# A change to a kernel

A Trainium2 kernel in Tile. Each change is traced through the code before it is run; then its result is given, and at the end why.

## The inputs

From the reference program:

~~~python
D_MODEL = 1024
BATCH = 1
SEQ = 256
DEPTH = 2
GRID_W = 64
CTX_LEN = 256
EPS = 1e-6
ROPE_BASE = 10000.0
ATTN_BLOCK = 128
A_HEADS = 4
A_DK = 128
A_DV = 128
A_WIDTH = A_HEADS * A_DK
HGRN_CHUNK = 16
B_HEADS = 4
B_HALF = 64
B_DV = 2 * B_HALF
B_WIDTH = B_HEADS * B_DV
EVEN_IN = 5 * A_WIDTH + 3 * B_WIDTH
C_HEADS = 16
C_KV_HEADS = 4
C_HEAD_DIM = 64
C_WINDOW = 128
ODD_IN = (C_HEADS + 2 * C_KV_HEADS) * C_HEAD_DIM
N_EXPERTS = 16
N_GROUPS = 4
EXPERTS_PER_GROUP = N_EXPERTS // N_GROUPS
TOP_K = 2
D_EXPERT = 1024
MOE_BLOCK = 128
N_EVEN = (DEPTH + 1) // 2
N_ODD = DEPTH // 2
F32 = jnp.float32
DEPTH_2 = 1
F_GROUP_W = 128
F_WIDTH = D_MODEL // 2
F_GROUPS = F_WIDTH // F_GROUP_W
D_INNER = (3 * D_MODEL) // 2
SSD_HEAD_DIM = 64
SSD_HEADS = D_INNER // SSD_HEAD_DIM
SSD_GROUPS = 4
D_STATE = 128
CONV_W = 3
CHUNK = 128
CONV_CH = D_INNER + 2 * SSD_GROUPS * D_STATE
N_BRANCH = 2
P_IN = F_WIDTH + D_INNER + CONV_CH + 2 * SSD_HEADS + N_BRANCH * D_MODEL
EC_FACTOR = 2
def setup_inputs(seed=0):
    out = dict(first_inputs(seed))
    for name, value in second_inputs(seed + 1).items():
        if name != "x":
            out[name + "_2"] = value
    return out
def setup_inputs(seed=0):
    import zlib
    import numpy as np
    out = dict(_drawn_inputs(seed))
    spreads = {}
    factors = {'hgrn_lb_logits': 3.872,
     'hgrn_onorm_g': 3.215,
     'swa_sink': 8.0,
     'norm_ffn_post_2': 4.029,
     'd_skip_2': 2.953}
    for name, (base, spread) in spreads.items():
        noise = np.random.default_rng([zlib.crc32(name.encode()), seed]).standard_normal(out[name].shape)
        drawn = base * np.exp(spread * noise) if base else spread * noise
        out[name] = __import__('jax').numpy.asarray(drawn.astype(out[name].dtype))
    for name, factor in factors.items():
        out[name] = (out[name] * factor).astype(out[name].dtype)
    return out
~~~

## The kernel

This version passes the check below. Parts that the changes do not touch are left out, as marked.

~~~python
import math
from contextlib import ExitStack
import concourse.bass as bass
import concourse.tile as tile
from concourse import mybir
F = mybir.dt.float32
FR = mybir.dt.float32r
BF = mybir.dt.bfloat16
I32 = mybir.dt.int32
U8 = mybir.dt.uint8
AF = mybir.ActivationFunctionType
OP = mybir.AluOpType
AX = mybir.AxisListType
D = 1024
KT = 8
# ... lines 16 to 18 left out
        self.off, self.n, self.parts = {}, 0, []
    def add(self, name, a):
        a = a.reshape(128, -1)
        self.off[name] = (self.n, a.shape[1])
        self.n += a.shape[1]
        self.parts.append(a)
    def array(self):
        import numpy as np
        return np.ascontiguousarray(np.concatenate(self.parts, axis=1).astype(np.float32, copy=False))
def pack_params(inp):
# ... lines 29 to 32 left out
    def rep(v):
        v = np.asarray(v).reshape(1, -1)
        return np.broadcast_to(v, (128, v.shape[1]))
# ... lines 36 to 65 left out
def pack_consts():
    import numpy as np
    f = np.float32
    i = np.arange(128)
    p = Pack()
    p.add("id", np.eye(128))
# ... lines 72 to 79 left out
    t = np.arange(256)
    inv = (f(1.0) / (f(10000.0) ** (np.arange(0, 32, 2, dtype=f) / f(32)))).astype(f)
# ... lines 82 to 91 left out
    q = np.arange(256)
# ... lines 93 to 104 left out
    p.add("sln", (-np.sin(th) * s).reshape(2, 128, 256).transpose(1, 0, 2))
    p.add("e24", (i[:, None] % 32 == np.arange(24)[None, :]) & (i[:, None] < 96))
    p.add("stk", ((i[:, None] % 32) == np.arange(16)[None, :]))
    p.add("grp", i[:, None] == 32 * np.arange(4)[None, :])
    p.add("e16", np.broadcast_to(np.arange(16), (128, 16)))
    p.add("d4", np.broadcast_to(4 - np.arange(4), (128, 4)))
    lane = i[:, None] + 128 * np.arange(4)[None, :]
# ... lines 112 to 118 stand in the diff
    out = {}
    for part, names in CONST_PARTS.items():
        q = Pack()
        for n in names:
            o, w = p.off[n]
            i = list(p.off).index(n)
            q.add(n, p.parts[i])
        out[part] = q
    return out
CONST_PARTS = {
    "con": ["id", "e24", "trif", "trib", "stk", "grp", "e16", "d4", "lane", "slot32"],
    "tmp": ["mnegf", "mnegb", "band", "tris"],
    "iota": ["iota"],
# ... lines 132 to 138 stand in the diff
    i = np.arange(128)
    m = np.zeros((128, 7, 128), np.float32)
    for l in range(7):
        h = 1 << l
        m[:, l] = (i[:, None] // (2 * h) == i[None, :] // (2 * h)) & (i[:, None] // h != i[None, :] // h)
    return m.reshape(128, 896)
# ... lines 145 to 150 left out
class Weights:
    def __init__(self, tiles, per):
        self.tiles, self.per = tiles, per
    def __call__(self, k, i, j):
        return self.tiles[k // self.per][:, k % self.per, i:j]
class Ahead:
    def __init__(self, k, W, seq):
        self.k, self.W, self.seq, self.w, self.next = k, W, list(seq), {}, None
    def prepare(self):
        self.next = None
        if self.seq and self.seq[0]:
# ... lines 162 to 164 left out
            self.next = self.k.parts(self.w[c0], m)
    def take(self, h, n):
        while self.seq[0] is None:
            self.seq.pop(0)
        if self.next is None:
# ... lines 170 to 174 left out
class K:
    def __init__(self, tc, A, poff, coff, probe, stop):
        self.tc, self.nc, self.A = tc, tc.nc, A
# ... lines 178 to 184 left out
    def C(self, name):
        if name == "ones":
            return self.ones
        for part, off in self.coff.items():
            if name in off:
                o, n = off[name]
                return self.cons[part][:, o:o + n]
    def load_const(self, part, tile, eng=None):
        n = sum(w for _, w in self.coff[part].values())
        (eng or self.nc.scalar).dma_start(tile[:, :n], self.A[part])
        self.cons[part] = tile
    def ps(self, n=512, name="ps"):
        t = self.psum.tile([128, 512], F, name="ps")
        return t[:, :n] if n != 512 else t
    def phase(self, n4, n3, n2, nw=0, keep=False):
        self.end_phase(keep)
        self.nphase += 1
        pool = lambda on, w, n, side: on.enter_context(
            self.tc.tile_pool(name=f"work{w}_{self.nphase}", bufs=n, side=side))
# ... lines 204 to 231 left out
    def u4(self, name="u4"):
        return self.big[1024].tile([128, 1024], F, tag="u4", name=name)
    def u3(self, name="u3"):
        return self.big[768].tile([128, 768], F, tag="u3", name=name)
    def u2(self, name="u2"):
        return self.big[512].tile([128, 512], F, tag="u2", name=name)
    def x4(self, name="x"):
        return self.xp.tile([128, 1024], F, tag="x", name=name)
    def sm(self, n, dt=F, name="sm"):
        w = 32 if n <= 32 else 64 if n <= 64 else 128
        return self.smalls[w].tile([128, n], dt, tag=f"s{w}", name=name)
    def keep(self, n, name, dt=F):
        return self.const.tile([128, n], dt, name=name)
    def mm(self, out, lhsT, rhs, start, stop):
        self.nc.tensor.matmul(out, lhsT, rhs, start=start, stop=stop)
    def tr(self, out, in_):
        self.nc.tensor.transpose(out, in_, self.C("id"))
    def copy(self, out, in_, eng=None):
        if eng is None:
            self.flip ^= 1
            eng = "v" if self.flip else "s"
        if eng == "v":
            self.nc.vector.tensor_copy(out, in_)
        else:
            self.nc.scalar.activation(out, in_, AF.Copy)
    def ts(self, out, a, s1, s2=None, op0=OP.mult, op1=None):
        if s2 is None:
            self.nc.vector.tensor_scalar(out, a, s1, None, op0=op0)
        else:
            self.nc.vector.tensor_scalar(out, a, s1, s2, op0=op0, op1=op1 or OP.add)
    def tt(self, out, a, b, op):
        self.nc.vector.tensor_tensor(out, a, b, op=op)
    def mul(self, out, a, b):
        self.tt(out, a, b, OP.mult)
    def add(self, out, a, b):
        self.tt(out, a, b, OP.add)
    def stt(self, out, a, s, b, op0, op1):
        self.nc.vector.scalar_tensor_tensor(out, a, s, b, op0=op0, op1=op1)
    def act(self, out, in_, f, **kw):
        self.nc.scalar.activation(out, in_, f, **kw)
# ... lines 272 to 276 left out
        tiles = []
# ... lines 278 to 284 left out
        tiles = []
# ... lines 286 to 323 left out
    def square(self, acc, views, j, nt, scale=None, eng=None):
# ... lines 325 to 335 left out
        for b in range(n // 128):
            self.nc.tensor.matmul(acc[32 * b:32 * b + 32, 0:128], self.C("ones")[:, 0:32],
                                  s[:, b * 128:(b + 1) * 128], start=(j == 0), stop=(j == nt - 1),
                                  tile_position=(0, 32 * b))
# ... lines 340 to 347 left out
    def rms_steps(self, cols, width, acc=None):
        n = sum(t.shape[-1] for t in cols[0])
        if acc is None:
            acc = self.ps(128)
# ... lines 352 to 366 left out
        self.act(t, c, AF.Exp, scale=-1.0)
        self.ts(t, t, 1.0, op0=OP.add)
# ... lines 369 to 372 left out
        for _ in self.gemv_steps(*a):
            pass
    def gemv_steps(self, src, cs, bias, modT, chunks):
        for n in chunks:
            w = self.wcols(src, n * 512)
            pg = self.ps(128)
            for kt in range(KT):
                for g in range(4):
                    self.nc.tensor.matmul(pg[32 * g:32 * g + 32, :], cs[:, kt, :],
                                          w(kt, g * 128, (g + 1) * 128),
                                          start=(kt == 0), stop=(kt == KT - 1),
                                          tile_position=(0, 32 * g))
# ... lines 385 to 404 left out
        for kt in range(KT):
# ... lines 406 to 415 left out
    def stat_add(self, st, h, b, v):
# ... lines 417 to 422 left out
        if i == 1:
            for j in range(2):
                x = self.u2("xT").rearrange("p (k n) -> p k n", k=2)
                self.copy(x, st["tp"][j])
                for k in range(2):
                    m = 4 * h + 2 * j + k
                    g = 32 * (m % 4)
                    self.nc.tensor.matmul(st["raw"][g:g + 32, 256 * q:256 * q + 256], st["ra"][:, q, m, :], x[:, k],
                                          start=(m < 4 and q == 0), stop=(m >= 4), tile_position=(0, g),
                                          skip_group_check=True)
    def logits(self, st):
        nb = 2 * st["n"]
        r = self.token_rms(st["s"])
        kr = self.keep(nb, "rtok")
# ... lines 437 to 449 left out
    def token_squares(self, v, scale=1.0):
# ... lines 451 to 469 left out
    def normed(self, X, diag, a, c, out):
        for m in range(KT):
# ... lines 472 to 474 left out
            hi, lo, v = out(m)
# ... lines 476 to 481 left out
    def pieces(self, t, n):
        return [t[:, 1024 // n * j:1024 // n * (j + 1)] for j in range(n)]
# ... lines 484 to 489 left out
    def shift_rows(self, S, i, t=None):
# ... lines 491 to 494 left out
    def normmod(self, parts, A, S, rp=None):
# ... lines 496 to 498 left out
        per = 1024 // n
# ... lines 500 to 509 left out
    def first_norm(self, parts, cs, mod):
        acc = self.ps(128)
# ... lines 512 to 521 left out
        A = self.keep(16, "a0").rearrange("p (k i) -> p k i", i=2)
        h = [[], []]
        for half in range(2):
# ... lines 525 to 530 left out
            for j in (4 * half, 4 * half + 2):
# ... lines 532 to 539 left out
                hi, lo = (self.u4(n).rearrange("p (k n) -> p k n", k=2) for n in ("hh", "hl"))
# ... lines 541 to 566 left out
        live = [s if isinstance(s, tuple) else (s, 1) for s in streams]
# ... lines 568 to 581 left out
    def even(self, hT, fill):
# ... lines 583 to 587 left out
        first = {"fwd": 512, "bwd": 1024, "q": 0, "v": 1536, "aq": 2560, "ak": 3072, "av": 3584, "g": 2048}
# ... lines 589 to 679 left out
        on = self.keep(1, "on_half")
# ... lines 681 to 809 left out
        acc = self.ps(128)
# ... lines 811 to 841 left out
        mx, sm = self.sm(2), self.sm(2)
# ... lines 843 to 864 left out
        at = self.u2("at")
# ... lines 866 to 933 left out
    def route_steps(self, p, nb, l, after_counts=None):
# ... lines 935 to 938 left out
        self.act(aff, p, AF.Exp, scale=-1.0)
        self.ts(aff, aff, 1.0, op0=OP.add)
# ... lines 941 to 973 left out
        self.oh = (oh1, oh2)
        out = self.keep(6 * nb, f"rt{l}").rearrange("p (j b) -> p j b", j=6)
        e16 = self.C("e16").unsqueeze(1).to_broadcast([128, nb, 16])
        for k, oh in enumerate((oh1, oh2)):
            self.total(oh, pre, nb, out[:, 2 + k])
        def rest():
# ... lines 980 to 982 left out
            ws = self.sm(nb)
# ... lines 984 to 987 left out
    def moe0(self, X, htok, srow, kr, lg, modT):
        nc, A = self.nc, self.A
        self.load_const("iota", self.u2("ciota"))
        h2d = self.dram.tile([640, 1024], F, name="h2d")
# ... lines 992 to 1012 left out
        e, r, wt = rt[:, 0:2], rt[:, 2:4], rt[:, 4:6]
# ... lines 1014 to 1034 left out
        self.ts(ov, r, 127.5, op0=OP.is_gt)
        Wg, Wu, Wd = A["moe_w_gate"][0], A["moe_w_up"][0], A["moe_w_down"][0]
        w = self.wrows(Wg[0])
        ready = [self.wparts(w, kt) for kt in range(READY)]
        def add(b, f, t):
            if b % 2 == 0:
                self.shift_rows(modT[:, 40:48, :], b // 2, t)
            self.mul(f, f, t)
            self.add(X[b], X[b], f)
        self.overflow(0, 512, 128, rt, cnt, ov, lambda: h2d, add)
        last = 15 * 128
        pos = self.keep(8, "pos0").rearrange("p (k b) -> p k b", k=2)
# ... lines 1047 to 1049 left out
        self.ts(posi, pos, float(last), op0=OP.min)
# ... lines 1051 to 1055 left out
        xT = self.t8(xg[0])
# ... lines 1057 to 1072 left out
        ys, held = {}, []
# ... lines 1074 to 1080 left out
        def weights():
            self.ring2_end()
            held.extend(self.wtile(2, 1024) for _ in range(3))
            p = self.ps()
            for b in range(4):
                o, u = self.sm(128), self.sm(128)
                self.ts(o, iota, pos[:, 0, b:b + 1], wt[:, 0, b:b + 1], OP.is_equal, OP.mult)
                self.ts(u, iota, pos[:, 1, b:b + 1], wt[:, 1, b:b + 1], OP.is_equal, OP.mult)
                self.add(o, o, u)
                self.tr(p[:, b * 128:(b + 1) * 128], o)
            self.copy(held[2][:, 1, 0:512], p, "s")
        py, nxt = None, {}
        for x in range(16):
# ... lines 1094 to 1105 left out
            if x < 15:
                xT = nxt["x"]
# ... lines 1108 to 1139 left out
    def overflow(self, l, T, C, rt, cnt, ov, store_h, add):
        nc, tc, A = self.nc, self.tc, self.A
# ... lines 1142 to 1148 left out
        with tc.If(most > C):
            h2d = store_h()
# ... lines 1151 to 1157 left out
            ow = self.dram.tile([ns + 1024, 1], F, name=f"ow{l}")
# ... lines 1159 to 1166 left out
            tgt, tr = v(self.sm(2 * nb)), v(self.sm(2 * nb))
# ... lines 1168 to 1177 left out
            for k in range(2):
                for b in range(nb):
                    at = bass.IndirectOffsetOnAxis(ap=ti[:, k, b:b + 1], axis=0)
                    nc.gpsimd.indirect_dma_start(out=otok, out_offset=at, in_=tki[:, b:b + 1], in_offset=None)
                    at = bass.IndirectOffsetOnAxis(ap=ti[:, k, b:b + 1], axis=0)
                    nc.gpsimd.indirect_dma_start(out=ow, out_offset=at, in_=rt[:, 4 + k, b:b + 1], in_offset=None)
            Wg, Wu, Wd = A["moe_w_gate"][l], A["moe_w_up"][l], A["moe_w_down"][l]
            ix, wx = self.keep(1, f"ix{l}", I32), self.keep(1, f"wx{l}")
            xg, hT = self.u4("xgo"), self.u4("hTo").rearrange("p (k n) -> p k n", k=8)
            xT = self.u4("xTo").rearrange("p (k n) -> p k n", k=8)
            wb = [self.u4("wo") for _ in range(2)]
            pb = [self.ps() for _ in range(4)]
            with tc.For_i(0, 16) as e:
                ne = nc.values_load(ci[0:1, bass.ds(e, 1)], min_val=0, max_val=T)
                for r in range(NB):
                    with tc.If(ne > C + 128 * r):
                        s0 = e * (NB * 128) + r * 128
# ... lines 1195 to 1225 left out
    def split(self, w, hi, lo):
        self.act(hi.bitcast(FR), w, AF.Copy)
        self.tt(lo.bitcast(FR), w, hi, OP.subtract)
    def halves(self, views, name):
        n = views[0].shape[-1]
        per, new = (3, self.u3) if len(views) == 12 else (1024 // n, self.u4)
        hs, ls = [], []
        for j in range(0, len(views), per):
            hi, lo = new(name + "h"), new(name + "l")
# ... lines 1235 to 1240 left out
    def parts(self, w, m):
        hi, lo = (self.u4(t).rearrange("p (k n) -> p k n", k=8) for t in ("hi", "lo"))
# ... lines 1243 to 1245 left out
    def proj3s(self, hl, h, n):
        hi, lo = hl
        p = self.ps(n)
        for kt in range(KT):
# ... lines 1250 to 1252 left out
    def rows_product(self, src, nk, x):
        acc = [self.ps() for _ in range(4)]
        for k in range(nk):
# ... lines 1256 to 1258 left out
            hi, lo = self.u4("hi"), self.u4("lo")
# ... lines 1260 to 1268 left out
    def rows_product_tok(self, src, nk, x):
        acc = [[self.ps(), self.ps()] for _ in range(2)]
        for k in range(nk):
# ... lines 1272 to 1274 left out
            hi, lo = self.u4("hi"), self.u4("lo")
# ... lines 1276 to 1283 left out
    def t8(self, x):
        hi, lo = (self.u4(n).rearrange("p (k n) -> p k n", k=8) for n in ("xh", "xl"))
# ... lines 1286 to 1292 left out
    def wparts(self, w, kt):
        hi, lo = self.u4("hi"), self.u4("lo")
        self.split(w(kt, 0, 1024), hi, lo)
        return hi, lo
    def product(self, x, w, inside={}, ready=()):
        p = [self.ps() for _ in range(2)]
        for kt in range(KT):
            hi, lo = ready[kt] if kt < len(ready) else self.wparts(w, kt)
# ... lines 1301 to 1307 left out
    def odd(self, hp, start, context, fill):
        nc, A = self.nc, self.A
# ... lines 1310 to 1316 left out
        def project():
# ... lines 1318 to 1331 left out
            for b in range(4):
                p = self.ps(256)
                for kt in range(KT):
                    for j, (x, u) in enumerate(((0, 0), (0, 1), (1, 0))):
                        self.mm(p, hp[x][kt][:, b * 128:(b + 1) * 128], wv[u][kt // 4][:, kt % 4, :].bitcast(FR),
                                kt == 0 and j == 0, kt == KT - 1 and j == 2)
# ... lines 1338 to 1340 left out
                v.append(t[:, b % 2, :])
# ... lines 1342 to 1345 left out
        def query(j, p):
# ... lines 1347 to 1350 left out
            made.append(j)
# ... lines 1352 to 1354 left out
        def rotate():
# ... lines 1356 to 1362 left out
            for m in range(2):
# ... lines 1364 to 1366 left out
                for j in range(2):
# ... lines 1368 to 1371 left out
                    kd.append(k)
                    yield None
            yield from queries(range(FIRST, 8))
        def attend(i, b):
            r = slice(64 * i, 64 * i + 64)
            c = slice(b * 128, (b + 1) * 128)
            for j in range(8):
# ... lines 1379 to 1390 left out
                self.act(Pm, s, AF.Exp, scale=0.125, bias=mx, accum_out=sm[:, 0:1])
                self.act(sm[:, 1:2], mx, AF.Exp, bias=sk[:, h:h + 1])
# ... lines 1393 to 1399 left out
                for n in range(4):
                    self.tr(pt[:, n * 128:(n + 1) * 128], Pm[:, n * 128:(n + 1) * 128])
                at = self.u2("at")
                self.copy(at, pt, "s")
                yield None
                for n in range(4):
                    nc.tensor.matmul(po[j][0][r, c], v[n][:, (h // 4) * 64:(h // 4) * 64 + 64],
                                     at[:, n * 128:(n + 1) * 128], start=(n == 0), stop=(n == 3),
                                     tile_position=(0, 64 * i))
# ... lines 1409 to 1412 left out
                    self.copy(Y[j // 2][:, j % 2, :], po[j][0])
                yield None
        def slowly():
            for i, _ in enumerate(fill):
                yield None
                for _ in range(PACE[i % 2]):
# ... lines 1419 to 1442 stand in the diff
                p = self.ps()
                for k in range(4):
                    kt = 4 * j + k
                    for b in range(2):
                        self.mm(p[:, k * 128:(k + 1) * 128], htok[b][:, kt * 128:(kt + 1) * 128],
                                oh[:, b * 128:(b + 1) * 128], b == 0, b == 1)
                for k in range(4):
                    kt = 4 * j + k
                    v, a, c = p[:, k * 128:(k + 1) * 128], gain[:, kt, 0:1], shift[:, kt, 0:1]
                    if k % 2:
                        self.act(xT[g][:, kt, :], v, AF.Identity, scale=a, bias=c)
# ... lines 1454 to 1465 stand in the diff
        def silu(x, p):
            s[x] = self.u2("sgs")[:, :n]
            self.act(s[x], p, AF.Silu)
        def down(hT, w):
            py = self.ps(n)
            for ft in range(8):
                g, j = ft // nj, ft % nj
                for dg in range(G):
                    self.nc.tensor.matmul(py[dg * S:(dg + 1) * S, :],
                                          hT[:, j * 128 + g * S:j * 128 + (g + 1) * S],
# ... lines 1476 to 1505 stand in the diff
            for j in range(nj):
                self.tr(pt[:, j * 128:(j + 1) * 128], s[x][:, j * 128:(j + 1) * 128])
            hT = self.u2("hTs")
            self.copy(hT[:, :n], pt)
# ... lines 1510 to 1525 stand in the diff
        rest()
        e, r, wt = rt[:, 0:2], rt[:, 2:4], rt[:, 4:6]
        ov = self.keep(4, "ov1").rearrange("p (k b) -> p k b", k=2)
        self.ts(ov, r, 63.5, op0=OP.is_gt)
# ... lines 1530 to 1557 stand in the diff
                self.ring2_end()
                self.fill_big = {**base, **{w: own.enter_context(self.tc.tile_pool(name=f"fill{w}", bufs=n, side="right"))
                                            for w, n in ((1024, FILL[2]), (768, FILL[3]))}}
            if x >= FILL[0]:
                self.big = self.fill_big
                for _ in range(FILL[1] if x < 16 else 1000):
                    next(fill, None)
                self.big = base
        gate = self.u2("gate")
        for j in range(2):
            p = self.ps()
# ... lines 1569 to 1583 stand in the diff
                self.shift_rows(modT[:, 40:48, :], 0, t)
            self.mul(f, f, t)
            for h in range(2):
                self.add(acc[b][h], acc[b][h], f[:, 512 * h:512 * h + 512])
        self.big = self.fill_big
        self.overflow(1, 256, 64, rt, cnt, ov, store_h, add)
        self.big = base
        return acc, own.close
# ... lines 1592 to 1601 left out
    def conv_silu(self, out, p, ch, rows):
        n = 256 // rows
        u = self.u2("cu")[:, :256]
        self.act(u, p, AF.Identity, scale=self.cw[:, 1, ch:ch + 1], bias=self.cb[:, ch:ch + 1])
# ... lines 1606 to 1618 left out
    def to_tok(self, t, n, name):
        o = (self.u3 if n == 3 else self.u4)(name).rearrange("p (b n) -> p b n", b=2)
        for b in range(2):
            p = self.ps(n * 128)
            for m in range(n):
                self.tr(p[:, m * 128:(m + 1) * 128], t[:, m, b * 128:(b + 1) * 128])
            self.copy(o[:, b, :], p)
        return o
    def dt_part(self, hT, tag):
# ... lines 1628 to 1630 left out
        for kt in range(KT):
            self.mm(p[0:48], w(kt, 0, 48), hT[kt], kt == 0, kt == KT - 1)
# ... lines 1633 to 1641 left out
        self.ts(z, e, 2.0, op0=OP.add)
# ... lines 1643 to 1653 left out
        self.ts(v, v, 0.0, op0=OP.max)
# ... lines 1655 to 1659 left out
        for j, src in enumerate((v, e)):
            for b in range(2):
                self.nc.tensor.transpose(p[:, j * 96 + b * 48:j * 96 + b * 48 + 48],
                                         src[:, b * 128:(b + 1) * 128], self.C("id")[0:48, 0:48])
# ... lines 1664 to 1697 left out
        X = []
# ... lines 1699 to 1727 left out
    def mixer2(self, hT, hp, X, coef):
        nc, A = self.nc, self.A
# ... lines 1730 to 1827 left out
        parts = {}
        def normed(k):
            g, j = k // 3, k % 3
            if j == 0:
                hi, lo = parts[g] = [self.u3(n).rearrange("p (m n) -> p m n", m=3) for n in ("yh", "yl")]
# ... lines 1833 to 1843 left out
        ps = drive(prod)
# ... lines 1845 to 1877 left out
    def scan_group(self, g, got):
# ... lines 1879 to 1890 left out
        first = [True] * 4
        for d in range(2):
# ... lines 1893 to 1895 left out
            for h0 in (0, 3):
# ... lines 1897 to 1909 left out
                for b in range(2):
                    for j in range(3):
                        hl = h0 + j
                        pr, i = hl // 2, hl % 2
                        bank = 2 * (pr // 2) + i
                        c = (pr % 2) * 256 + b * 128
                        nc.tensor.matmul(pd[pr // 2][64 * i:64 * i + 64, c:c + 128],
                                         xd[:, b, hl * 64:hl * 64 + 64], E[:, b, j],
                                         start=first[bank], stop=(d == 1), tile_position=(0, 64 * i),
                                         skip_group_check=True)
# ... lines 1920 to 1930 left out
        for pr in range(3):
            v = yt[:, pr, :]
            po, pe = self.ps(), self.ps()
            for d in range(2):
                self.mm(pe[:, d * 256:d * 256 + 256], self.selp[0:96, 3 * g + pr].rearrange("p i q -> p (i q)"),
                        ac3[0:96, d, :], True, True)
                for b in range(2):
                    o = slice(d * 256 + b * 128, d * 256 + b * 128 + 128)
# ... lines 1939 to 1949 left out
    def post(self, X, mix, corow, scale=1.0):
        n = len(mix[0])
        s = self.token_squares(mix, scale)
        t = [self.pieces(self.u4("pt"), n) for _ in range(2)]
        X = [self.pieces(x, n) for x in X]
        co = self.pieces(corow, n)
# ... lines 1956 to 1963 left out
    def moe2(self, X, kr, p, gain, shift, fill):
        nc, A = self.nc, self.A
# ... lines 1966 to 1969 left out
        self.tt(aff, n3(p), mx.unsqueeze(2).to_broadcast([128, 2, 16]), OP.subtract)
# ... lines 1971 to 1974 left out
        self.mul(aff, aff, s.unsqueeze(2).to_broadcast([128, 2, 16]))
        pa = self.ps(256)
        for b in range(2):
            self.nc.tensor.transpose(pa[0:16, b * 128:(b + 1) * 128], aff[:, b, :], self.C("id"))
        at, wk = self.u2("eat")[0:16, 0:256], self.u2("ewk")[0:16, 0:256]
        self.copy(at, pa[0:16], "v")
        self.copy(wk, pa[0:16], "v")
        for _ in range(4):
# ... lines 1983 to 1985 left out
        self.tt(wk, wk, at, OP.not_equal)
        pm = self.ps(32)
        for b in range(2):
            self.nc.tensor.transpose(pm[:, b * 16:(b + 1) * 16], wk[:, b * 128:(b + 1) * 128],
                                     self.C("id")[0:16, 0:16])
        M = self.sm(32, BF, name="Mb").rearrange("p (b n) -> p b n", n=16)
# ... lines 1992 to 1994 left out
        pre, _ = self.counts(M, 2, 2)
        self.ts(pre, pre, 64.0, op0=OP.add)
# ... lines 1997 to 1999 left out
        slot = self.C("slot32")
        def onehot(j):
            t = self.u2("oh")
            for b in range(2):
                self.tt(t[:, b * 128:(b + 1) * 128].rearrange("p (e s) -> p e s", e=4),
                        slot.unsqueeze(1).to_broadcast([128, 4, 32]),
                        pre[:, b, 4 * j:4 * j + 4].unsqueeze(2).to_broadcast([128, 4, 32]), OP.is_equal)
                self.ts(t[:, b * 128:(b + 1) * 128], t[:, b * 128:(b + 1) * 128], kr[:, b:b + 1])
            return t
        def onehotw(x):
            t = self.u2("ow")
            for b in range(2):
                self.ts(t[:, b * 128:(b + 1) * 128].rearrange("p (e s) -> p e s", e=4),
# ... lines 2013 to 2020 stand in the diff
        self.const = pool("const", 1)
        self.smalls = {w: pool(f"small{w}", b) for w, b in ((32, 24), (64, 10), (128, 4))}
        self.ring = pool("ring", RING)
        self.xp = pool("xp", 4)
        self.psum = pool("psum", 8, space=bass.MemoryType.PSUM)
        self.dram = pool("dram", 1, space=bass.MemoryType.DRAM)
        self.phase(*PHASES["even"])
        self.par = self.const.tile([128, A["par"].shape[1]], F, name="par")
        nc.scalar.dma_start(self.par, A["par"])
        parts = self.load_x()
        self.cons = {}
        self.load_const("con", self.const.tile([128, A["con"].shape[1]], F, name="con"))
# ... lines 2033 to 2038 left out
        if self.stop == "moe1":
            drive(self.late_consts())
        if self.stop == "moe1":
            self.gemv(A["ada_w"][1], cs, self.P("adab1"), mod1, range(12))
            return self.run1(self.load_tokens())
        hT = self.first_norm(parts, cs, mod0)
        def fill(got):
# ... lines 2046 to 2048 left out
        YT = self.even(hT, fill)
        ws = [self.wcols(A["even_w_out"][0], c) for c in (0, 512)]
        X = self.load_tokens()
        a1, s1 = self.coef(mod0, self.P("nffn0"), 4, "a1"), mod0[:, 24:32, :]
        st = self.stat(2, self.router_w(A["router_w"]), a1, s1)
        arow, srow = {}, []
        htok = [self.u4("htok") for _ in range(4)]
        def rows(h):
            for i in range(2):
                arow[i, h] = self.row_half(a1[:, 4 * h:4 * h + 4, i:i + 1], self.u2("arow"))
                if h:
                    srow.append(self.shift_rows(s1, i))
        def done(h, b, v):
            self.stat_add(st, h, b, v)
            nc.gpsimd.tensor_tensor(htok[b][:, 512 * h:512 * h + 512], v, arow[b // 2, h], op=OP.mult)
        self.out_proj(ws, YT, X, mod0, rows, done)
        kr, lg = self.logits(st)
        self.phase(*PHASES["moe0"], keep=True)
        finish = self.moe0(X, htok, srow, kr, lg, mod0)
        if self.stop == "moe0":
# ... lines 2069 to 2074 left out
    def late_consts(self):
        nc, A = self.nc, self.A
        t = self.u4("cmask")
        nc.sync.dma_start(t[:, 0:896], A["msk"])
        self.load_const("rope", self.u4("crope"), nc.sync)
# ... lines 2080 to 2082 left out
        self.load_const("tmp", self.u4("ctmp"), nc.sync)
# ... lines 2084 to 2092 left out
        nc.vector.tensor_copy(self.idb, self.C("id"))
        self.bandb = self.keep(512, "bandb", BF).rearrange("p (b n) -> p b n", b=2)
        nc.vector.tensor_copy(self.bandb, self.C("band").rearrange("p (b n) -> p b n", b=2))
    def run1(self, X, finish=None):
        tc, nc, A = self.tc, self.nc, self.A
        s = [self.sm(4).rearrange("p (b h) -> p b h", h=2) for _ in range(2)]
        if finish:
            drive(finish(0, s[0]))
        self.phase(*PHASES["odd"])
        self.load_const("rope", self.u4("crope"))
# ... lines 2103 to 2105 left out
        H = [[self.u4(n).rearrange("p (k n) -> p k n", k=2) for _ in range(4)] for n in ("hh", "hl")]
        def part(q):
            Xq = X[2 * q:2 * q + 2]
            if not finish:
                for b in range(2):
                    for h in range(2):
                        v = Xq[b][:, 512 * h:512 * h + 512]
                        self.act(self.u2("sq"), v, AF.Square, accum_out=s[q][:, b, h:h + 1])
# ... lines 2114 to 2116 left out
            c = slice(256 * q, 256 * q + 256)
# ... lines 2118 to 2120 left out
        hp = [[t[:, k].bitcast(FR) for t in x for k in range(2)] for x in H]
        YT = self.odd(hp, part(0), part(1), self.gemv_steps(A["w_mod_2"][0], self.cs2, self.P("adab2"), mod2, range(12)))
        ws = [self.wcols(A["odd_w_out"][0], c) for c in (0, 512)]
        a3, s3 = self.coef(mod1, self.P("nffn1"), 4, "a3"), mod1[:, 24:32, :]
        st = self.stat(1, self.router_w(A["router_w"]), a3, s3)
        X = X[0:2]
        self.out_proj(ws, YT, X, mod1, lambda h: None, lambda h, b, v: self.stat_add(st, h, b, v))
# ... lines 2128 to 2134 stand in the diff
                t = self.x4("dump")
                for h in range(2):
                    self.copy(t[:, 512 * h:512 * h + 512], acc[b][h])
                self.nc.gpsimd.dma_start(self.probe["x"][b * 128:(b + 1) * 128], t)
            return close()
        s = self.token_squares(acc)
        X = [self.x4("xt") for _ in range(2)]
        xp, fp = [self.pieces(t, 2) for t in X], self.pieces(self.frow, 2)
        for h in range(2):
            for b in range(2):
                self.mul(xp[b][h], acc[b][h], fp[h])
# ... lines 2146 to 2157 left out
        self.phase(*PHASES["mix2"])
        a5 = self.coef(mod2, self.P("norm_mix_pre"), 1, "a5")
        t = [[self.u4(n).rearrange("p (k n) -> p k n", k=4) for _ in range(2)] for n in ("hTh", "hTl", "hT")]
        at = lambda m: [x[m // 4][:, m % 4] for x in t]
        drive(self.normed(X, diag, a5[:, :, 0], mod2[:, 0:8, 0], at))
        hh, hl, hT = zip(*[at(m) for m in range(KT)])
        hp = [[v.bitcast(FR) for v in x] for x in (hh, hl)]
# ... lines 2165 to 2167 left out
    def state_pool(self):
        self.end_phase()
        self.states = ExitStack()
        self.hp = self.states.enter_context(self.tc.tile_pool(name="states", bufs=4))
    def run2(self, X, mod2, hT, hp):
        tc, nc, A = self.tc, self.nc, self.A
        co = self.keep(16, "co").rearrange("p (j k) -> p j k", j=2)
        for j, (g, c) in enumerate((("norm_mix_post", 16), ("norm_ffn_post", 40))):
# ... lines 2176 to 2181 left out
        kr, lg = self.logits(st)
        self.end_states()
        self.phase(*PHASES["moe2"])
        row = []
        def fill(x):
            if x == 2:
                row.append(self.shift_rows(co[:, 1].unsqueeze(2), 0, self.x4("crow")))
        acc = self.moe2(X, kr, lg, a6, s6, fill)
        out = self.probe["x"] if self.probe else self.A["out"]
        for j, b in self.post(X, acc, row[0]):
            if j % 2:
                c = slice(256 * j - 256, 256 * j + 256)
                nc.sync.dma_start(out[b * 128:(b + 1) * 128, c], X[b][:, c])
    def load_tokens(self):
        X = [self.x4("x") for _ in range(4)]
# ... lines 2197 to 2199 left out
    def load_x(self):
        parts = []
        for q in range(2):
            X = []
            for j in range(0, KT, 4):
                t = self.x4("x").rearrange("p (k n) -> p k n", k=4)
                self.nc.sync.dma_start(t, self.A["xT"][j * 128:(j + 4) * 128, 256 * q:256 * q + 256]
                                       .rearrange("(k p) n -> p k n", p=128))
                X += [t[:, k, :] for k in range(4)]
            parts.append((X, q))
        return parts
def layouts(inp):
# ... lines 2212 to 2217 left out
    a["xT"] = np.ascontiguousarray(a["xtok"].T)
    a["x2T"] = np.ascontiguousarray(np.asarray(inp["ctx_2"])[0].T)
    for n in WEIGHTS:
        a[n] = np.ascontiguousarray(inp[n])
    return a, p.off, {part: q.off for part, q in c.items()}
WEIGHTS = ["ada_w", "even_w_in", "even_w_out", "odd_w_qkv", "odd_w_out", "router_w", "moe_w_gate",
           "moe_w_up", "moe_w_down", "w_mod_2", "w_in_2", "w_fourier_2", "w_ssd_out_2", "w_out_2",
           "w_router_2", "w_e_gate_2", "w_e_up_2", "w_e_down_2"]
RING = 7
# ... lines 2227 to 2234 stand in the diff
    with ExitStack() as stack:
        k.run(stack)
        k.end_states()
def kernel(**inputs):
    import numpy as _np
    import concourse.bacc as _bacc
# ... lines 2241 to 2244 left out
    A, feed = {}, {}
    for name, a in arrays.items():
        feed[f"in_{name}_dram"] = a
        A[name] = nc.dram_tensor(f"in_{name}_dram", a.shape, _mybir.dt.from_np(a.dtype), kind="ExternalInput").ap()
    A["out"] = nc.dram_tensor("out_0_dram", (256, 1024), F, kind="ExternalOutput").ap()
# ... lines 2250 to 2254 left out
~~~

## The check

Each version is built for the chip and then run in the instruction-level simulator with its race detector on. The run must end, and the outputs must be finite and agree with the reference within bounds. A version can fail by a data race, a semaphore race, a deadlock, NaN or inf, wrong values, a read of memory that it has not written, or a refusal by the build. The simulator fills memory that was never written with NaN and refuses most reads of bytes that still belong to an earlier tile. Tile gives a tile its slot at its first write; tiles of one tag take their slots in the order in which the code first writes them, while other ready work may be reordered; a deadlock over slots is found when the kernel is built.

## Change 1, to the kernel above

~~~diff
--- before.py
+++ after.py
@@ -112,7 +112,8 @@
     p.add("lane", np.concatenate([lane, lane + 512], axis=1))
     p.add("iota", np.broadcast_to(np.arange(128), (128, 128)))
     p.add("slot32", np.broadcast_to(np.arange(32), (128, 32)))
-    p.add("slot", np.broadcast_to(np.arange(1024), (128, 1024)))
+    p.add("slot256", np.broadcast_to(np.arange(256), (128, 256)))
+    p.add("slotp", i[:, None] % 64 + 64 * np.arange(16)[None, :])
     return p
 def const_parts():
     p = pack_consts()
@@ -132,7 +133,7 @@
     "rope": ["rot", "cos", "sin", "dup"],
     "dft1": ["cs", "cl"],
     "dft2": ["sln"],
-    "slots": ["slot"],
+    "slots": ["slot256", "slotp"],
 }
 def level_masks():
     import numpy as np
@@ -1419,24 +1420,40 @@
                     yield None
         self.weave(project(), other(), rotate(), *[attend(i, b) for b in range(2) for i in range(2)], slowly())
         return self.halves([Y[j // 2][:, j % 2, :] for j in range(8)], "Y")
-    def combine(self, acc, y, owT, G, first):
+    def combine(self, acc, ys, owT, G, first):
         S, n = 128 // G, 1024 // G
-        for dg in range(G):
-            r = slice(dg * S, dg * S + S)
-            for b in range(2):
-                self.nc.tensor.matmul(acc[b][dg], owT[r, b * 128:(b + 1) * 128], y[r, :n],
-                                      start=(first and (b == 0 or G == 2)), stop=False, skip_group_check=True,
-                                      tile_position=(dg * S, 0))
-    def experts(self, htok, gain, shift, onehot, onehotw, G, Wg, Wu, Wd, fill, gate=None):
+        for b in range(2):
+            for y in ys:
+                for dg in range(G):
+                    r = slice(dg * S, dg * S + S)
+                    self.nc.tensor.matmul(acc[b][dg], owT[r, b * 128:(b + 1) * 128], y[r, :n],
+                                          start=(first and (b == 0 or G == 2)), stop=False, skip_group_check=True,
+                                          tile_position=(dg * S, 0))
+    def experts(self, htok, gain, shift, onehot, weights, G, Wg, Wu, Wd, fill, gated, acc, parts=None):
         S, n = 128 // G, 1024 // G
         nj = n // 128
-        bank = [self.ps() for _ in range(4)]
-        if G == 2:
-            acc = [bank[0:2], bank[2:4]]
-        else:
-            acc = [[p[:, b * 256:(b + 1) * 256] for p in bank] for b in range(2)]
+        per = 256 // S if parts else G
         xT, s = {}, {}
+        def group4(g):
+            oh = onehot(g)
+            xT[g] = []
+            for j in range(KT):
+                if j % 4 == 0:
+                    t = self.u4("xTs").rearrange("p (k n) -> p k n", k=4)
+                if j % 2 == 0:
+                    p = self.ps().rearrange("p (k n) -> p k n", k=2)
+                for i, (b, m) in enumerate((b, m) for b in range(2) for m in range(2)):
+                    self.mm(p[:, j % 2], parts[m][b][:, j * 128:(j + 1) * 128].bitcast(FR),
+                            oh[:, b * 256:(b + 1) * 256].bitcast(FR), i == 0, i == 3)
+                a, c = gain[:, j, 0:1], shift[:, j, 0:1]
+                if j % 2:
+                    self.act(t[:, j % 4], p[:, j % 2], AF.Identity, scale=a, bias=c)
+                else:
+                    self.ts(t[:, j % 4], p[:, j % 2], a, c, OP.mult, OP.add)
+                xT[g].append(t[:, j % 4])
         def group(g):
+            if parts:
+                return group4(g)
             oh = onehot(g)
             xT[g] = self.u4("xTs").rearrange("p (k n) -> p k n", k=8)
             for j in range(2):
@@ -1454,12 +1471,13 @@
                     else:
                         self.ts(xT[g][:, kt, :], v, a, c, OP.mult, OP.add)
         def first(x, w):
-            if x % G == 0 and x // G not in xT:
-                group(x // G)
-            p, s0 = self.ps(n), x % G * S
+            if x % per == 0 and x // per not in xT:
+                group(x // per)
+            p, s0 = self.ps(n), x % per * S
             for kt in range(KT):
+                a = xT[x // per][kt] if parts else xT[x // per][:, kt]
                 for g in range(G):
-                    self.nc.tensor.matmul(p[g * S:(g + 1) * S, :], xT[x // G][:, kt, s0:s0 + S],
+                    self.nc.tensor.matmul(p[g * S:(g + 1) * S, :], a[:, s0:s0 + S],
                                           w(kt, g * n, (g + 1) * n),
                                           start=(kt == 0), stop=(kt == KT - 1), tile_position=(0, g * S))
             return p
@@ -1476,30 +1494,15 @@
                                           w(ft, dg * n, (dg + 1) * n),
                                           start=(ft == 0), stop=(ft == 7), tile_position=(0, dg * S))
             return py
-        def weights(x):
-            ow = onehotw(x)
-            p = self.ps(256)
-            for b in range(2):
-                self.tr(p[:, b * 128:(b + 1) * 128], ow[:, b * 128:(b + 1) * 128])
-            t = self.u2("owT")
-            self.copy(t[:, :256], p)
-            return t
-        def gated(p):
-            y = self.u2("ys")
-            if gate is None:
-                self.copy(y[:, :n], p)
-            else:
-                self.mul(y[:, :n], p, gate)
-            return y
         silu(0, first(0, self.wrows(Wg[0])))
         last = None
         for x in range(16):
             if last:
-                y = gated(last[0])
+                y = gated(*last)
             p = first(x, self.wrows(Wu[x]))
             self.mul(s[x], s[x], p)
             if last:
-                self.combine(acc, y, last[1], G, x == 1 and gate is None)
+                self.combine(acc, y, last[1], G, x == 1 and not parts)
             if x < 15:
                 p = first(x + 1, self.wrows(Wg[x + 1]))
             pt = self.ps(n)
@@ -1510,16 +1513,10 @@
             if x < 15:
                 silu(x + 1, p)
             owT = weights(x)
-            if x == 0 and gate is not None:
-                for b in range(2):
-                    for h in range(2):
-                        self.nc.tensor.matmul(acc[b][h], self.C("id"), htok[b][:, 512 * h:512 * h + 512], start=True,
-                                              stop=False, skip_group_check=True)
             fill(x)
             last = down(hT, self.wrows(Wd[x])), owT
-        self.combine(acc, gated(last[0]), last[1], G, False)
+        self.combine(acc, gated(*last), last[1], G, False)
         fill(16)
-        return acc
     def moe1(self, X, kr, lg, gain, shift, modT, fill):
         nc, A = self.nc, self.A
         rt, cnt, rest = self.route(lg, 2, 1)
@@ -1530,28 +1527,52 @@
         pos = self.keep(4, "pos1").rearrange("p (k b) -> p k b", k=2)
         self.stt(pos, e, 64.0, r, OP.mult, OP.add)
         self.stt(pos, ov, -4096.0, pos, OP.mult, OP.add)
-        slot = self.C("slot")
+        bank = [self.ps() for _ in range(4)]
+        acc = [bank[0:2], bank[2:4]]
+        for b in range(2):
+            for h in range(2):
+                nc.tensor.matmul(acc[b][h], self.C("id"), X[b][:, 512 * h:512 * h + 512], start=True, stop=False,
+                                 skip_group_check=True)
+        XH = [self.x4("xh") for _ in range(2)]
+        for b in range(2):
+            self.act(XH[b].bitcast(FR), X[b], AF.Copy, scale=kr[:, b:b + 1])
+            self.stt(X[b].bitcast(FR), X[b], kr[:, b:b + 1], XH[b], OP.mult, OP.subtract)
+        row = self.u4("row").rearrange("p (j n) -> p j n", j=2)
+        for j, v in enumerate((pos, wt)):
+            p = self.ps()
+            for k in range(2):
+                for b in range(2):
+                    c = 256 * k + 128 * b
+                    self.tr(p[:, c:c + 128], v[:, k, b:b + 1].to_broadcast([128, 128]))
+            self.copy(row[:, j], p)
+        slot, slotp = self.C("slot256"), self.C("slotp")
         def onehot(j):
             t = self.u2("oh")
+            at = self.sm(4).rearrange("p (k b) -> p k b", k=2)
+            self.ts(at, pos, float(-256 * j), op0=OP.add)
             for b in range(2):
-                o = t[:, b * 128:(b + 1) * 128]
-                s = slot[:, j * 128:(j + 1) * 128]
-                u = self.sm(128)
-                self.ts(o, s, pos[:, 0, b:b + 1], kr[:, b:b + 1], OP.is_equal, OP.mult)
-                self.ts(u, s, pos[:, 1, b:b + 1], kr[:, b:b + 1], OP.is_equal, OP.mult)
-                self.add(o, o, u)
+                o, u = t[:, b * 256:(b + 1) * 256], self.u2("ohk")[:, :256]
+                self.ts(u, slot, at[:, 0, b:b + 1], op0=OP.is_equal)
+                self.stt(o.bitcast(FR), slot, at[:, 1, b:b + 1], u, OP.is_equal, OP.add)
             return t
-        def onehotw(x):
-            t = self.u2("ow")
-            for b in range(2):
-                o = t[:, b * 128:(b + 1) * 128]
-                s = slot[:, x * 64:(x + 1) * 64]
-                u = self.sm(64)
-                self.ts(o[:, 0:64], s, pos[:, 0, b:b + 1], wt[:, 0, b:b + 1], OP.is_equal, OP.mult)
-                self.ts(u, s, pos[:, 1, b:b + 1], wt[:, 1, b:b + 1], OP.is_equal, OP.mult)
-                self.add(o[:, 0:64], o[:, 0:64], u)
-                self.copy(o[:, 64:128], o[:, 0:64], "v")
-            return t
+        def weights(x):
+            c, t, ws = slotp[:, x:x + 1], self.u2("owk").rearrange("p (k n) -> p k n", k=2), self.sm(1)
+            for k in range(2):
+                r = row[:, :, 256 * k:256 * k + 256]
+                self.stt(t[:, k], r[:, 0], c, r[:, 1], OP.is_equal, OP.mult)
+            o = self.u2("owT")[:, 0:256]
+            nc.vector.scalar_tensor_tensor(t[:, 0], t[:, 0], 0.0, t[:, 1], op0=OP.add, op1=OP.add, accum_out=ws)
+            self.ts(o.bitcast(FR), t[:, 0], 0.0, op0=OP.not_equal)
+            self.wslot[x] = ws
+            return o.bitcast(FR)
+        self.wslot, done = {}, []
+        def gated(p, owT):
+            t = self.u2("ys")
+            self.stt(t, p, self.wslot[len(done)], gate, OP.mult, OP.mult)
+            done.append(1)
+            hi, lo = self.u2("ysh"), self.u2("ysl")
+            self.split(t, hi, lo)
+            return hi.bitcast(FR), lo.bitcast(FR)
         base, own = self.big, ExitStack()
         def more(x):
             if x == FILL[0]:
@@ -1569,15 +1590,17 @@
             for k in range(4):
                 self.tr(p[:, k * 128:(k + 1) * 128], modT[:, 40 + 4 * j + k, 0:1].to_broadcast([128, 128]))
             self.copy(gate[64 * j:64 * j + 64], p[64 * j:64 * j + 64])
-        acc = self.experts(X, gain, shift, onehot, onehotw, 2, A["moe_w_gate"][1], A["moe_w_up"][1],
-                           A["moe_w_down"][1], more, gate)
+        self.experts(None, gain, shift, onehot, weights, 2, A["moe_w_gate"][1], A["moe_w_up"][1],
+                     A["moe_w_down"][1], more, gated, acc, (XH, X))
         def store_h():
             h2d = self.dram.tile([384, 1024], F, name="h2d1")
             arow, srow = self.shift_rows(gain, 0), self.shift_rows(shift, 0)
             for b in range(2):
-                self.stt(X[b], X[b], kr[:, b:b + 1], arow, OP.mult, OP.mult)
-                self.add(X[b], X[b], srow)
-                nc.gpsimd.dma_start(h2d[b * 128:(b + 1) * 128, :], X[b])
+                h = self.u4("hrow")
+                self.add(h, XH[b], X[b])
+                self.mul(h, h, arow)
+                self.add(h, h, srow)
+                nc.gpsimd.dma_start(h2d[b * 128:(b + 1) * 128, :], h)
             return h2d
         def add(b, f, t):
             if b == 0:
@@ -2013,8 +2036,23 @@
                         slot.unsqueeze(1).to_broadcast([128, 4, 32]),
                         pre[:, b, x:x + 1], sel[:, b, x:x + 1], OP.is_equal, OP.mult)
             return t
-        return self.experts(X, gain, shift, onehot, onehotw, 4, A["w_e_gate_2"][0], A["w_e_up_2"][0],
-                            A["w_e_down_2"][0], fill)
+        def weights(x):
+            ow = onehotw(x)
+            p = self.ps(256)
+            for b in range(2):
+                self.tr(p[:, b * 128:(b + 1) * 128], ow[:, b * 128:(b + 1) * 128])
+            t = self.u2("owT")
+            self.copy(t[:, :256], p)
+            return t
+        def gated(p, owT):
+            y = self.u2("ys")
+            self.copy(y[:, :256], p)
+            return [y]
+        bank = [self.ps() for _ in range(4)]
+        acc = [[p[:, b * 256:(b + 1) * 256] for p in bank] for b in range(2)]
+        self.experts(X, gain, shift, onehot, weights, 4, A["w_e_gate_2"][0], A["w_e_up_2"][0], A["w_e_down_2"][0],
+                     fill, gated, acc)
+        return acc
     def run(self, stack):
         tc, nc, A = self.tc, self.nc, self.A
         pool = lambda n, b, **k: stack.enter_context(tc.tile_pool(name=n, bufs=b, **k))
@@ -2128,7 +2166,7 @@
         kr, lg = self.logits(st)
         self.state_pool()
         self.phase(*PHASES["moe1"])
-        self.load_const("slots", self.u4("cslot"))
+        self.load_const("slots", self.u2("cslot"))
         acc, close = self.moe1(X, kr, lg, a3, s3, mod1, self.ctx2_steps(mod2))
         if self.stop == "moe1":
             for b in range(2):
@@ -2227,8 +2265,8 @@
 PACE = (1, 2)
 FIRST = 4
 READY = 3
-FILL = (3, 5, 12, 2)
-PHASES = {"even": (20, 0, 11), "moe0": (20, 0, 3, 2), "odd": (15, 0, 21), "moe1": (3, 0, 9, 7), "mix2": (13, 10, 4),
+FILL = (3, 5, 9, 2)
+PHASES = {"even": (20, 0, 11), "moe0": (20, 0, 3, 2), "odd": (15, 0, 21), "moe1": (5, 0, 13, 5), "mix2": (13, 10, 4),
           "moe2": (2, 0, 11, 9)}
 def body(tc, A, poff, coff, probe=None, stop=None):
     k = K(tc, A, poff, coff, probe, stop)
~~~

### Trace

**1. The diff, hunk by hunk.**
- `pack_consts`: `slot` (1024 columns) becomes `slot256` (256) and `slotp` (16). `CONST_PARTS["slots"]` follows.
- `combine`: takes a list `ys`; loop order is now b, y, dg.
- `experts`: no longer allocates `acc`; gets `weights`, `gated`, `acc`, `parts`. New `group4` uses u4 and PSUM tag `ps`. `first` indexes by `per`.
- `moe1`: 4 PSUM banks and the identity matmuls move to the front; new `XH` (tag x), `row` (u4), new `onehot`, `weights`, `gated` (u2, `sm`).
- `store_h`: new `hrow` tiles (u4).
- `moe2`: gets its own `weights`, `gated`, banks.
- `cslot` moves from u4 to u2. `FILL[2]` goes 12 to 9; moe1's phase goes (3,0,9,7) to (5,0,13,5).

**2. Constants.** Is every name found, and does the tile hold it? 256+16 = 272 columns, `u2` has 512, and `load_const` fills `tile[:, :n]` with n = 272. `C` finds both names in part "slots". No printed line reads `"slot"` any more. `slotp[p,x] = p%64 + 64x`: x=0 gives 0..63 twice, x=15 gives 960..1023 twice.

**3. `combine` under moe2.** G=4, S=32, n=256; `acc[b][dg] = bank[dg][:, 256b:...]`. On x==1, b=0 starts banks 0..3, clearing each bank's bits. Then b=1 with `start=False` finds clear bits in the other 256 columns and overwrites, which is the idiom the Trainium skill's PSUM page gives. Later writes add. Bank dg is written only by row tile dg, so the hazard of two row tiles in one bank does not arise.

**4. `combine` under moe1.** G=2, `acc[b][dg]` is one bank each. `first` is `x == 1 and not parts`, hence False; the bits were set by `start=True` on `self.C("id")` times X over 512 columns. hi then lo go from the same row tile into one bank, in queue order. Operand widths: `owT[r, 128b:...]` is [64,128], `y[r,:512]` is [64,512], and both are FR. Producers: `o.bitcast(FR)` from `ts`, and `split` writes hi and lo as FR. The bank mixes fp32 and FR products, both accumulating in fp32.

**5. X overwritten.** Does the residual survive? The identity matmuls read X before `self.stt(X[b].bitcast(FR), ...)`; Tile keeps that write-after-read. XH = rounded X·kr, X becomes X·kr − XH. `store_h` rebuilds with `self.add(h, XH[b], X[b])`, then gain row and shift row, the same h as before. `run1` afterwards works from `acc`, not X.

**6. Tag x.** `xp` has 4 slots. X[0:2] hold two; X[2:4] were last used as odd's context, as `X = X[0:2]` drops them, so XH takes those two. All four stay held until `store_h`. Could the fill request a tag-x tile? `ctx2_steps` is left out, so that is open; the printed `fill_big` replaces only 1024 and 768 pools. The later `self.x4("xt")` comes after the overflow, when all four are released.

**7. `onehot` and `group4`.** j=0: at = pos; j=3: at = pos − 768, matched against 0..255. Overflowed entries are pos − 4096, never matched. `o = (slot==at1) + u` is 0 or 1, exact in FR. In `group4` p is [128,2,256]; j=0 runs four matmuls (b,m) with start at i=0 and stop at i=3, then j=1 restarts in the same bank. That clears bits, not j=0's data, and group j=0 is closed. DVE reads half 0 and ACT half 1 of one bank; Tile's same-bank tracking serialises these. Two u4 tiles hold k=4 each of 256 columns: 1024, exact.

**8. `first`.** moe1: per = 256/64 = 4; x=5 uses group 1, s0 = 64. x=15 uses group 3, s0 = 192. moe2: per = G = 4, s0 = 32·(x%4), as before. At x=3 the next gate calls `group(1)` after `Wu[3]`, so group 0 is finished in program order.

**9. `row` and `weights`.** tr of `v[:,k,b:b+1]` broadcast gives out[i,tok] = v[tok]; column 256k+128b. `wt` is written because `rest()` runs earlier. `t[:,k] = (pos==c)*wt`; then t0+t1, with `accum_out=ws` summing 256 elements of which at most one is nonzero. An empty slot gives ws=0 and an all-zero owT, so the shift-only garbage there is multiplied by zero and stays finite. The mask `not_equal 0` loses only a token of weight 0. The Trainium skill does not say how this instruction's accumulator combines; with a sum the result is the slot's weight, on both halves.

**10. `gated`.** `wslot[len(done)]`: the first call (x=1) uses 0, the last uses 15. PSUM `p` is the only PSUM tensor input; `gate` is SBUF, ws a pointer scalar. Legal. Same-engine write then scalar read (`ws`) is waited on by Tile.

**11. ACT Copy with `scale=kr[:, b:b+1]`.** ACTIVATE accepts a per-partition scale pointer by the ScalarE page. The tables page notes that Copy has its own operand handling in the back end, without details. A small open risk.

**12. Slots.** u4: 5 = `row` + two of the old group + two of the new; `cslot` left this tag. u2: `cslot`, `gate`, owT, owk, ys, ysh, ysl, two sgs, hTs, oh, ohk = 12 of 13, and many do not overlap. s32: ws lives from `weights(x)` to the next `gated`, two at most of 24. PSUM: 4 banks held, 4 left; `group4` takes a slot before the gate product's p, and `gated` frees py before the up product's p. The fill's hold across yields is unseen.

**13. Space.** KiB per partition, taking the ring tile as 8: 3·4+9·2+7·8 = 86 becomes 5·4+13·2+5·8 = 86. With the fill pools: 30+48+6 = 84 becomes 46+36+6 = 88. Does 88 fit? `state_pool` opens before both moe1 and mix2, and mix2 (13,10,4) takes 52+30+8 = 90 beside those states in the passing version. So 88 is below an accepted total.

**14. Fill with 9 u4 slots.** The overflow in `fill_big` needs arow, srow, hrow, then xgo, hTo, xTo and two wo; the row tiles are released after `store_h`'s DMAs. That fits 9. The fill's own need is in left-out lines.

**15. Weighing.** No printed line yields a fault. The riskiest new access is the in-place FR rewrite of X after its use as residual; it is closed by the identity matmuls ahead of it and Tile's write-after-read tracking. What remains is a slot deadlock in the unseen fill (tag x or 9 u4 slots), then a refusal of an FR row-tiled matmul or of Copy's scale operand. The forecast is that the version passes.

Verdict before the run: it passes the check (chance of passing: 71 in 100).

### Result

The version deadlocked.

~~~text
DeadlockException: Deadlock detected!
Tile srow_15865 (needed by I-15863, BassTileConditionalBlock from kernel.py::1150) is waiting for a slot of tag 'u4' of pool 'fill1024' (bufs=9); only 1 of that tag's slots is held (by srow_15608), but this control-flow block can't start until as many are free as its body uses.
Tile w_16927 (needed by I-16928, InstDMACopy from kernel.py::282) is waiting for a slot of tag 'w' (without tag= or offset=, a tile's tag is its name) of pool 'ring' (bufs=7); all of that tag's slots are held by w_16578, w_16580, w_16626, w_16628, w_16749, w_16751, w_16925.
If the tiles on a line above must be live at the same time, raise bufs= for their tag or give some of them another tag.
  line 2288, in kernel: with tile.TileContext(nc) as tc:
~~~

## Trying a fix

The `If` block of `overflow` opens on `self.fill_big`. Its body wants `u4` slots from `fill1024`, which has 9; `srow_15608` holds one, so 8 are free. The body names two `srow` rows, two `hrow`, `xgo`, `hTo`, `xTo` and two `wo`: 9 at least. `FILL[2]` falling from 12 to 9 sets this off, and `hrow` adds demand. The held row is likely `self.frow`, made by the left-out fill through `shift_rows`; `run1` reads it only after the block, so neither can go first. The `ring` line, 7 of 7 held, likely follows from later weights waiting behind the block. The repair must free that ninth slot. Three more slots would cost 12 KiB; the base `u4` pool has idle slots once the experts end, so the row can move there.

~~~diff
--- before.py
+++ after.py
@@ -1609,4 +1609,7 @@
             for h in range(2):
                 self.add(acc[b][h], acc[b][h], f[:, 512 * h:512 * h + 512])
+        frow = self.u4("frow")
+        self.copy(frow, self.frow, "v")
+        self.frow = frow
         self.big = self.fill_big
         self.overflow(1, 256, 64, rt, cnt, ov, store_h, add)
~~~

After `fill(16)` the base pool is current, and `row` and the `xTs` tiles are finished, so a base slot is available for the copy. The original row is then released before the block, leaving all 9 `fill1024` slots. The base pool outlives the read in `run1`, and space is unchanged. The risks are that `srow_15608` is not `self.frow`, that the body counts more than 9, or that a later fault was hidden. Chance of passing: 72 in 100.

The patched version was refused by the build.

~~~text
DOES NOT COMPILE: [INTERNAL_ERROR] [NCC_INLA001] Unhandled exception with message: === BIR verification failed ===
Reason: Instruction output is consumed by FP32r matmult I-12967 but is not rounded to FP32r
Instruction: I-3836
Opcode: DMACopy
Instruction Source: (DMACopy: I-3836)Source Kernel "kernel:"File "kernel.py",line 2239
Output index: 0
Argument AP:
Access Pattern: [[1024,128],[1,1024]]
Offset: 0
Memory Location: {x_3832}@SB<0,116672>(128x4096)#Internal DebugInfo: <x_3832||[128, 1024]>
[cut]
~~~

### A second try, on top of the first

The run shows no deadlock message: the first fault is gone, and a verifier refusal it hid now shows. `x_3832` is a [128, 1024] tile filled by DMACopy I-3836 and consumed by FP32r matmult I-12967, and the DMA output is not rounded. In `moe1`, `self.stt(X[b].bitcast(FR), ...)` rewrites the residual tile in place, and `group4` reads it as `parts[1]` through `bitcast(FR)`. The verifier thus holds every writer of that tile to the rule, the loading DMA included, though a rounded write follows. The low half needs a tile of its own. Tag x has 4 slots, so the scaled row goes first to a `u4` tile, which releases `X[b]`; `split` then writes both halves. Other printed FR operands, `oh`, `owT`, `ysh` and `ysl`, have FR writers only.

~~~diff
--- before.py
+++ after.py
@@ -1534,8 +1534,12 @@
                 nc.tensor.matmul(acc[b][h], self.C("id"), X[b][:, 512 * h:512 * h + 512], start=True, stop=False,
                                  skip_group_check=True)
-        XH = [self.x4("xh") for _ in range(2)]
+        XH, XL = [], []
         for b in range(2):
-            self.act(XH[b].bitcast(FR), X[b], AF.Copy, scale=kr[:, b:b + 1])
-            self.stt(X[b].bitcast(FR), X[b], kr[:, b:b + 1], XH[b], OP.mult, OP.subtract)
+            xs = self.u4("xs")
+            self.ts(xs, X[b], kr[:, b:b + 1])
+            hi, lo = self.x4("xh"), self.x4("xl")
+            self.split(xs, hi, lo)
+            XH.append(hi)
+            XL.append(lo)
         row = self.u4("row").rearrange("p (j n) -> p j n", j=2)
         for j, v in enumerate((pos, wt)):
@@ -1592,5 +1596,5 @@
             self.copy(gate[64 * j:64 * j + 64], p[64 * j:64 * j + 64])
         self.experts(None, gain, shift, onehot, weights, 2, A["moe_w_gate"][1], A["moe_w_up"][1],
-                     A["moe_w_down"][1], more, gated, acc, (XH, X))
+                     A["moe_w_down"][1], more, gated, acc, (XH, XL))
         def store_h():
             h2d = self.dram.tile([384, 1024], F, name="h2d1")
@@ -1598,5 +1602,5 @@
             for b in range(2):
                 h = self.u4("hrow")
-                self.add(h, XH[b], X[b])
+                self.add(h, XH[b], XL[b])
                 self.mul(h, h, arow)
                 self.add(h, h, srow)
~~~

Both halves are fresh tiles written only through `bitcast(FR)`, so no unrounded writer remains. The first pair takes the 2 free x slots; the second takes those of `X[0]` and `X[1]`, released once the identity matmuls and the scaling have read them. The `xs` tiles need 2 of 5 `u4` slots before `row`, and no pool grows. The risks are a left-out later reader of `X`, a context tile still in a slot, another unrounded operand, or wrong values now first reached. Chance of passing: 77 in 100.

The patched version passed the check.

The pass confirms that the block can start once the copy has taken over the row, which bears out the guess that `self.frow` held the slot, though its allocation is in left-out lines. The block could not start with 8 slots free and can with 9, all that the pool has, so its body uses at least nine tiles; whether these are only the nine tiles counted above rests on left-out lines too. The pass also confirms that `XL` satisfies the verifier; the patched version was not run on a chip. The patch cures both faults for the check. It gives up a base `u4` slot for `frow` and the scaling fused into the split, and keeps `FILL` at 9.

## Why change 1 failed

A control-flow block starts only when as many slots of a tag are free as its body still needs, and a tile made before the block keeps its slot throughout if its last reader cannot go before the block. Here the late reader is `self.pieces(self.frow, 2)` in `run1`. Before change 1 the pool had 12 slots and the printed body asked for seven `u4` tiles, as `store_h` worked in `X`; that margin covered the row.

The second fault has another rule: here the tile read by an FP32r matmul had to be rounded to FP32r by its writers, and the verifier counted the loading DMA although a rounded write replaced its data before the read. Before the change `group` in moe1 read `X` without `bitcast(FR)`, so that rule did not touch it. The identity matmuls read it as plain fp32 and are no part of the fault.

On a chip. The build stops while the instructions are being ordered, so no program exists and nothing reaches a chip.

The trace in hindsight. Step 14 went wrong. It wrote "needs arow, srow, hrow, then xgo, hTo, xTo and two wo; the row tiles are released after `store_h`'s DMAs. That fits 9." It counted one `hrow` although the loop over b makes two, and it left no slot for a tile held from outside the block. `return acc, own.close` keeps the fill pools open past the overflow, and `run1` reads `self.frow` later. Together these pointed to a tile that outlives the block, though its allocation is not printed.

Steps 5 and 15 missed the second fault. Step 15 called the in-place FR rewrite of `X` the riskiest access, but closed it with the order of reads and writes. Order protects the values, yet it does not make the DMA a rounding writer. Step 4 asked who produces `owT` and `y`; the same question was due for `parts[m][b]` in `group4`.

Step 15 did name nine u4 slots as a possible deadlock, but placed it in the fill and not in the `tc.If` that follows, and its forecast that the version passes was wrong. Its sentence "No printed line yields a fault." was false as well: the `bitcast(FR)` of `parts[m][b]` in `group4` is printed. The sums in step 13 are right. The patched version keeps the nine slots.

To carry over. When a change adds tiles inside a `tc.If` body or lowers the `bufs` of the pool it draws on, count every tile of that tag in the body, loop trips included, and add the tiles made before the block and read after it. That total is the most that can be needed. Keep the slots that the body uses and the slots held across it within `bufs` together, for instance by more `bufs` or by moving the outliving tile to another pool before the block. When a change makes a matmul read a tile as FP32r, list all writers of that tile, its loading DMA included, and give the rounded values a tile of their own if one of them does not round.
